# A change to a kernel

A Trainium2 kernel in Tile. Each change is traced through the code before it is run; then its result is given, and at the end why.

## The inputs

From the reference program:

~~~python
D_MODEL = 1024
BATCH = 1
SEQ = 512
DEPTH = 2
DEC_BATCH = 1
DEC_SEQ = 256
PAST_LEN = 128
HEAD_DIM = 64
A_WIDTH = D_MODEL // 2
A_HEADS = A_WIDTH // HEAD_DIM
B_WIDTH = D_MODEL - A_WIDTH
IN_AB = 3 * A_WIDTH + 3 * B_WIDTH
DILATED_BRANCHES = ((128, 1), (512, 4), (2048, 16))
CONV_WIDTH = 3
ROPE_THETA = 500000.0
ROPE_DIM = HEAD_DIM // 4
RWKV_HEAD = 64
RWKV_HEADS = D_MODEL // RWKV_HEAD
DECAY_LORA = 64
AAA_LORA = 64
GATE_LORA = 128
GN_EPS = 64e-5
N_MEM = 256
CA_HEADS = 4
CA_HEAD_DIM = D_MODEL // CA_HEADS
FF_RAW = -(-8 * D_MODEL // 3)
D_FF = -(-FF_RAW // 256) * 256
N_EVEN = (DEPTH + 1) // 2
N_ODD = DEPTH // 2
RMS_EPS = 1e-6
NEG_INF = -1e30
kernel_name = 'hybrid_dilated_conv_rwkv7_encoder'
~~~

The reference program's inputs, by name, type and shape:

~~~text
x_prompt: float32 [1, 512, 1024]
x_sample: float32 [1, 256, 1024]
mem_prompt: float32 [1, 256, 1024]
mem_sample: float32 [1, 256, 1024]
norm_mix: float32 [2, 1024]
norm_cross: float32 [2, 1024]
norm_mem: float32 [2, 1024]
norm_ffn: float32 [2, 1024]
norm_final: float32 [1024]
ab_w_in: float32 [1, 1024, 3072]
ab_w_out: float32 [1, 1024, 1024]
ab_conv: float32 [1, 3, 512]
rw_mu: float32 [1, 6, 1024]
rw_wr: float32 [1, 1024, 1024]
rw_wk: float32 [1, 1024, 1024]
rw_wv: float32 [1, 1024, 1024]
rw_wo: float32 [1, 1024, 1024]
rw_w0: float32 [1, 2, 1024]
rw_w1: float32 [1, 2, 1024, 64]
rw_w2: float32 [1, 2, 64, 1024]
rw_a0: float32 [1, 2, 1024]
rw_a1: float32 [1, 2, 1024, 64]
rw_a2: float32 [1, 2, 64, 1024]
rw_g1: float32 [1, 1024, 128]
rw_g2: float32 [1, 128, 1024]
rw_kk: float32 [1, 1024]
rw_ka: float32 [1, 1024]
rw_rk: float32 [1, 16, 64]
rw_lnx_w: float32 [1, 1024]
rw_lnx_b: float32 [1, 1024]
ca_wq: float32 [2, 1024, 1024]
ca_wkv: float32 [2, 1024, 2048]
ca_wo: float32 [2, 1024, 1024]
ffn_wgu: float32 [2, 1024, 5632]
ffn_wdown: float32 [2, 2816, 1024]
~~~

## The kernel

This version passes the check below. Parts that the changes do not touch are left out, as marked.

~~~python
from contextlib import ExitStack, contextmanager
import concourse.bass as bass
import concourse.tile as tile
from concourse import mybir
from concourse.masks import make_identity
F32 = mybir.dt.float32
F32R = mybir.dt.float32r
I32 = mybir.dt.int32
AF = mybir.ActivationFunctionType
OP = mybir.AluOpType
AX = mybir.AxisListType
PSUM = bass.MemoryType.PSUM
D = 1024
KT = 8
SP, SS = 512, 256
T = SP + SS
SEQS = ((0, SP), (SP, T))
NMEM = 256
DFF = 2816
RMS_EPS = 1e-6
class Net:
    def __init__(self, ctx, tc, a, xs=None):
        self.ctx, self.tc, self.nc, self.a = ctx, tc, tc.nc, a
# ... lines 24 to 47 stand in the diff
    def consts(self):
        nc, a = self.nc, self.a
        self.ident = self.cst.tile([128, 128], F32, name="ident")
        make_identity(nc, self.ident)
        self.ones = self.cst.tile([128, 128], F32, name="ones")
        nc.vector.memset(self.ones, 1.0)
        rows, self.col = [], {}
        for n in ("norm_mix", "norm_cross", "norm_mem", "norm_ffn", "norm_final", "rw_mu", "rw_w0", "rw_a0",
                  "rw_kk", "rw_ka", "rw_rk", "rw_lnx_w", "rw_lnx_b", "ab_conv"):
# ... lines 57 to 63 left out
            self.col[n] = len(rows)
            rows += [(n, r)] + [None] * (r - 1)
        n_rows = len(rows)
        self.par = self.cst.tile([128, n_rows], F32, name="par")
        for t0 in range(0, n_rows, 128):
            n = min(128, n_rows - t0)
            stage = self.tp.tile([128, 128], F32, name="pstage", bufs=1)
            for i, rr in enumerate(rows):
                if rr is None:
# ... lines 73 to 78 left out
                flat = bass.AP(tensor=f.tensor, offset=f.offset + (lo - i) * 128, ap=[[128, hi - lo], [1, 128]])
                nc.sync.dma_start(stage[lo - t0:hi - t0, :], flat)
            ps = self.psm.tile([128, 128], F32, name="sm")
            nc.tensor.transpose(ps[:, :n], stage[:n, :], self.ident[:n, :n])
            nc.vector.tensor_copy(self.par[:, t0:t0 + n], ps[:, :n])
    def p(self, name, i, m):
        c = self.col[name] + i * 8 + m
        return self.par[:, c:c + 1]
    def load_x(self, srcs):
        nc = self.nc
        for src, (s0, s1) in zip(srcs, SEQS):
            for t0 in range(s0, s1, 128):
                st = self.ph.tile([128, D], F32, name="xstage", bufs=3)
                nc.sync.dma_start(st, src[t0 - s0:t0 - s0 + 128, :])
                for h in range(2):
                    ps = self.psm.tile([128, 4, 128], F32, name="sm")
                    for i in range(4):
                        nc.tensor.transpose(ps[:, i, :], st[:, (4 * h + i) * 128:(4 * h + i + 1) * 128], self.ident)
                    for i in range(4):
                        nc.any.tensor_copy(self.x[4 * h + i][:, t0:t0 + 128], ps[:, i, :])
    def rsqrt(self, v, n, eps, scale):
        nc = self.nc
        w = self.tp.tile([128, 16], F32, name="rs_w")
        nc.vector.tensor_scalar(w[:, :n], v, scale, eps, op0=OP.mult, op1=OP.add)
        return self.rsqrt_of(w, n)
    def rsqrt_of(self, w, n):
        nc = self.nc
        y = self.tp.tile([128, 16], F32, name="rs_y")
        t = self.tp.tile([128, 16], F32, name="rs_t")
        b = self.tp.tile([128, 16], I32, name="rs_b")
        nc.vector.tensor_single_scalar(b[:, :n], w[:, :n].bitcast(I32), 1, op=OP.arith_shift_right)
        nc.vector.tensor_scalar(y[:, :n].bitcast(I32), b[:, :n], -1.0, float(0x5f3759df), op0=OP.mult, op1=OP.add)
        for _ in range(4):
            nc.vector.tensor_mul(t[:, :n], y[:, :n], y[:, :n])
            nc.vector.scalar_tensor_tensor(t[:, :n], t[:, :n], -0.5, w[:, :n], op0=OP.mult, op1=OP.mult)
            nc.vector.scalar_tensor_tensor(y[:, :n], t[:, :n], 1.5, y[:, :n], op0=OP.add, op1=OP.mult)
# ... lines 115 to 121 stand in the diff
            nc.tensor.transpose(ps[:, t * 128:(t + 1) * 128], bc[:, t, :], self.ident)
        r = self.nrm.tile([128, T], F32, name="rstd", bufs=2)
        nc.scalar.copy(r[:, :n * 128], ps[:, :n * 128])
        return r
    def rstd(self, acc, n=6):
        nc = self.nc
        ps = self.psm.tile([128, 8], F32, name="sm")
# ... lines 129 to 132 left out
    def split(self, src, g=None, n=T, tag="xs", bufs=16):
        nc = self.nc
        pool = self.xsp if tag == "xs" else self.ph
        hi = pool.tile([128, T], F32R, name=tag, bufs=bufs)
        lo = pool.tile([128, T], F32R, name=tag, bufs=bufs)
        if g is None:
            nc.scalar.copy(hi[:, :n], src)
            nc.vector.tensor_sub(lo[:, :n], src, hi[:, :n].bitcast(F32))
        else:
            nc.scalar.activation(hi[:, :n], src, AF.Copy, scale=g)
            nc.vector.scalar_tensor_tensor(lo[:, :n], src, g, hi[:, :n].bitcast(F32), op0=OP.mult, op1=OP.subtract)
        return hi[:, :n], lo[:, :n]
    def norm_in(self, name, l):
        nc = self.nc
# ... lines 147 to 153 stand in the diff
            else:
                nc.scalar.activation(sq, self.x[m], AF.Square)
                nc.vector.tensor_add(acc, acc, sq)
        return out, self.rstd(acc)
    def wcols(self, w, r0, nk, c0, n):
        nc = self.nc
# ... lines 160 to 166 left out
    def wsplit(self, raw, nk, g, cw):
        nc = self.nc
        for j in range(0, g, cw):
# ... lines 170 to 172 left out
            nc.scalar.copy(hi[:, :, :m], raw[:, :, j:j + m])
# ... lines 174 to 176 left out
    def mm(self, ps, w, xs, start=True, stop=True, seqs=SEQS):
        nc = self.nc
        hi, lo = w
        n = len(xs)
        for k in range(n):
            xh, xl = xs[k]
            wh, wl = hi[:, k, :], lo[:, k, :]
            for s0, s1 in seqs:
                nc.tensor.matmul(ps[:, s0:s1], lhsT=wh, rhs=xh[:, s0:s1], start=start and k == 0, stop=False)
                nc.tensor.matmul(ps[:, s0:s1], lhsT=wh, rhs=xl[:, s0:s1], start=False, stop=False)
                nc.tensor.matmul(ps[:, s0:s1], lhsT=wl, rhs=xh[:, s0:s1], start=False, stop=stop and k == n - 1)
    def ffn(self, l):
        nc = self.nc
        xs, rstd = self.norm_in("norm_ffn", l)
        gu, dn = self.a["ffn_wgu"][l], self.a["ffn_wdown"][l]
        for h0, h1 in ((0, 8), (8, 16), (16, 22)):
            hid = []
            for j in range(h0, h1, 2):
                wg = self.wcols(gu, 0, 8, j * 128, 256)
                wu = self.wcols(gu, 0, 8, DFF + j * 128, 256)
# ... lines 197 to 209 stand in the diff
                    hid.append(self.split(u, tag="hid", bufs=16))
            for m, w in enumerate(self.wcols(dn, h0 * 128, h1 - h0, 0, D)):
                ps = self.pmm.tile([128, T], F32, name="mm")
                self.mm(ps, w, hid)
                nc.vector.tensor_add(self.x[m], self.x[m], ps)
    def mem_kv(self, l):
        nc, a = self.nc, self.a
        ss = self.tp.tile([128, 4], F32, name="mss")
        st = []
        for t in range(4):
            st.append(self.mst.tile([128, D], F32, name="mst", bufs=4))
            nc.sync.dma_start(st[t], a[("mem_prompt", "mem_sample")[t // 2]][(t % 2) * 128:(t % 2) * 128 + 128, :])
            sq = self.mst.tile([128, D], F32, name="msq", bufs=1)
            nc.scalar.activation(sq, st[t], AF.Square, accum_out=ss[:, t:t + 1])
# ... lines 224 to 227 left out
        for m in range(KT):
            ps = self.psm.tile([128, 512], F32, name="sm")
            for t in range(4):
                nc.tensor.transpose(ps[:, t * 128:(t + 1) * 128], st[t][:, m * 128:(m + 1) * 128], self.ident)
            ms.append(self.split(ps, self.p("norm_mem", l, m), 512))
        K = self.kv.tile([128, KT, 512], F32, name="K")
        V = self.kv.tile([128, 4, D], F32, name="V")
        for m, w in enumerate(self.wcols(a["ca_wkv"][l], 0, 8, 0, 2 * D)):
            ps = self.pmm.tile([128, T], F32, name="mm")
            self.mm(ps, w, ms, seqs=((0, 512),))
            if m < KT:
# ... lines 239 to 245 stand in the diff
                nc.tensor.transpose(p2[:, t, :], v[:, t * 128:(t + 1) * 128], self.ident)
            nc.vector.tensor_copy(V[:, :, m * 128:(m + 1) * 128], p2)
        return K, V
    def ca(self, l, kv):
        nc, a = self.nc, self.a
        K, V = kv
        xs, rstd = self.norm_in("norm_cross", l)
        wq = self.wcols(a["ca_wq"][l], 0, 8, 0, D)
        for h in range(4):
            q = []
            for i in range(2):
                ps = self.pmm.tile([128, T], F32, name="mm")
                self.mm(ps, next(wq), xs)
                q.append(self.ph.tile([128, T], F32, name="q", bufs=3))
                nc.vector.tensor_mul(q[i], ps, rstd)
            pT = self.ph.tile([128, 2, T], F32, name="pT", bufs=1)
            for t2 in range(3):
                s = t2 // 2
                ps = self.psm.tile([128, 2, NMEM], F32, name="sm")
# ... lines 265 to 269 left out
                mx = self.tp.tile([128, 2], F32, name="mx")
                nc.vector.reduce_max(mx, ps, axis=AX.X, negate=True)
                nc.vector.tensor_scalar_mul(mx, mx, 1.0 / 16)
                p = self.ph.tile([128, 2, NMEM], F32, name="p", bufs=2)
                den = self.tp.tile([128, 2], F32, name="den")
                for i in range(2):
                    nc.scalar.activation(p[:, i], ps[:, i], AF.Exp, bias=mx[:, i:i + 1], scale=1.0 / 16,
# ... lines 277 to 280 left out
                p2 = self.psm.tile([128, 2, 2, 128], F32, name="sm")
                for i in range(2):
                    for f in range(2):
                        nc.tensor.transpose(p2[:, f, i, :], p[:, i, f * 128:(f + 1) * 128], self.ident)
                nc.scalar.copy(pT[:, :, t2 * 256:(t2 + 1) * 256], p2.rearrange("p f i t -> p f (i t)"))
            o = []
            for c in range(2):
                ps = self.pmm.tile([128, T], F32, name="mm")
                for s, (s0, s1) in enumerate(SEQS):
# ... lines 290 to 292 left out
                o.append(self.split(ps, tag="o", bufs=4))
            for m, w in enumerate(self.wcols(a["ca_wo"][l], h * 256, 2, 0, D)):
                ps = self.pmm.tile([128, T], F32, name="mm")
                self.mm(ps, w, o)
                nc.vector.tensor_add(self.x[m], self.x[m], ps)
    def mixer0_tables(self, pool):
# ... lines 299 to 307 left out
        ph = self.ph
# ... lines 309 to 315 left out
        for i, (win, dil) in enumerate(((128, 1), (512, 4), (2048, 16))):
# ... lines 317 to 328 left out
        nc.vector.tensor_scalar(self.mask, self.cnt, 0.0, -1e30, op0=OP.is_equal, op1=OP.mult)
    def mixer0(self):
        nc, a = self.nc, self.a
        w_in, w_out = a["ab_w_in"][0], a["ab_w_out"][0]
        rot, cnt, mask = self.rot, self.cnt, self.mask
        shuf = list(range(8, 16)) + list(range(8)) + list(range(16, 32))
        xs, rstd = self.norm_in("norm_mix", 0)
# ... lines 336 to 346 stand in the diff
            nc.vector.tensor_add(z, z, r)
            return z
        for p in range(4):
            k = rotary(proj(512 + p * 128, tag="qk", bufs=4))
            q = rotary(proj(p * 128, 0.125, tag="qk", bufs=4))
            v = proj(1024 + p * 128)
            V = self.ph.tile([128, 6, 128], F32, name="V0", bufs=2)
            for h in range(2):
                ps = self.psm.tile([128, 3, 128], F32, name="sm")
                for i in range(3):
                    nc.tensor.transpose(ps[:, i, :], v[:, (3 * h + i) * 128:(3 * h + i + 1) * 128], self.ident)
                nc.scalar.copy(V[:, 3 * h:3 * h + 3, :], ps)
            py = self.pmm.tile([128, T], F32, name="mm")
            for h in range(2):
                hs = slice(64 * h, 64 * h + 64)
                pts = [self.ph.tile([128, 4, 512], F32, name="pT0", bufs=1), self.ph.tile([128, 2, 256], F32, name="pT1", bufs=1)]
                for s, (s0, s1) in enumerate(SEQS):
                    n = s1 - s0
                    pT = pts[s]
                    for t in range(n // 128):
                        off = 384 - 128 * t
                        ps = self.psm.tile([128, 512], F32, name="sm")
                        nc.tensor.matmul(ps[:, :n], lhsT=q[hs, s0 + t * 128:s0 + t * 128 + 128], rhs=k[hs, s0:s1],
                                         start=True, stop=True)
                        e = self.ph.tile([128, 512], F32, name="e", bufs=3)
                        mx = self.tp.tile([128, 1], F32, name="mx0")
                        nc.vector.tensor_tensor_reduce(e[:, :n], ps[:, :n], mask[:, off:off + n], -1.0, 3e38,
                                                       OP.add, OP.min, mx)
                        nc.scalar.activation(e[:, :n], e[:, :n], AF.Exp, bias=mx, scale=-1.0)
                        den = self.tp.tile([128, 1], F32, name="den0")
                        nc.vector.tensor_tensor_reduce(e[:, :n], e[:, :n], cnt[:, off:off + n], 1.0, 0.0,
                                                       OP.mult, OP.add, den)
                        nc.vector.reciprocal(den, den)
                        nc.vector.tensor_scalar_mul(e[:, :n], e[:, :n], den)
                        p2 = self.psm.tile([128, 4, 128], F32, name="sm")
                        for i in range(n // 128):
                            nc.tensor.transpose(p2[:, i, :], e[:, i * 128:(i + 1) * 128], self.ident)
                        nc.scalar.copy(pT[:, :, t * 128:(t + 1) * 128], p2[:, :n // 128])
                    for i in range(n // 128):
                        nc.tensor.matmul(py[hs, s0:s1], lhsT=V[:, s0 // 128 + i, hs], rhs=pT[:, i, :],
                                         start=i == 0, stop=i == n // 128 - 1)
            ya = self.split(py, tag="y", bufs=8)
            cg = proj(2048 + p * 128)
            h = proj(2560 + p * 128)
            U = self.ph.tile([128, T + 4], F32, name="U")
            yb = proj(1536 + p * 128)
            for i, (s0, s1) in enumerate(SEQS):
                o = 1 + 2 * i
                nc.gpsimd.memset(U[:, s0 + o - 1:s0 + o], 0.0)
                nc.gpsimd.memset(U[:, s1 + o:s1 + o + 1], 0.0)
                nc.vector.tensor_mul(U[:, s0 + o:s1 + o], cg[:, s0:s1], h[:, s0:s1])
                nc.vector.tensor_scalar_mul(h[:, s0:s1], U[:, s0 + o:s1 + o], self.cw(1, p))
                nc.vector.scalar_tensor_tensor(h[:, s0:s1], U[:, s0 + o - 1:s1 + o - 1], self.cw(0, p), h[:, s0:s1],
                                               op0=OP.mult, op1=OP.add)
                nc.vector.scalar_tensor_tensor(h[:, s0:s1], U[:, s0 + o + 1:s1 + o + 1], self.cw(2, p), h[:, s0:s1],
                                               op0=OP.mult, op1=OP.add)
            nc.vector.tensor_mul(h, h, yb)
            ybs = self.split(h, tag="y", bufs=8)
            wa = self.wcols(w_out, p * 128, 1, 0, D)
            wb = self.wcols(w_out, 512 + p * 128, 1, 0, D)
            for m in range(KT):
                ps = self.pmm.tile([128, T], F32, name="mm")
# ... lines 409 to 414 left out
    def mixer1_tables(self, c):
# ... lines 416 to 418 left out
        self.tri = c.tile([128, 2, 128], F32, name="tri")
        for d in range(2):
            for r in range(2):
                for q in range(2):
                    strict = q == d
                    nc.vector.tensor_scalar(self.tri[64 * r:64 * r + 64, d, 64 * q:64 * q + 64],
# ... lines 425 to 438 left out
        self.ka = c.tile([128, 2, 8], F32, name="ka2")
        nc.vector.tensor_scalar(self.ka[:, 0, :], self.par[:, k0:k0 + 8], 0.5, None, op0=OP.mult)
        nc.vector.tensor_scalar(self.ka[:, 1, :], self.par[:, k0:k0 + 8], -0.5, 1.0, op0=OP.mult, op1=OP.add)
        self.half = c.tile([128, 4, 8], F32, name="half")
        for i, nm in enumerate(("rw_w0", "rw_a0")):
            k0 = self.col[nm]
            nc.vector.tensor_scalar(self.half[:, 2 * i:2 * i + 2, :].rearrange("p a b -> p (a b)"),
                                    self.par[:, k0:k0 + 16], 0.5, None, op0=OP.mult)
    def mixer1_proj(self, dram, lora):
        nc, a = self.nc, self.a
# ... lines 449 to 455 stand in the diff
                acc = self.nrm.tile([128, T], F32, name="acc", bufs=1)
                nc.scalar.activation(acc, self.x[m], AF.Square)
            else:
                nc.scalar.activation(sq, self.x[m], AF.Square)
                nc.vector.tensor_add(acc, acc, sq)
        rstd = self.rstd(acc)
        xn = []
        for m in range(KT):
            z = self.ph.tile([128, T + 4], F32, name=f"xn{m}")
            xn.append(z)
            for i, (s0, s1) in enumerate(SEQS):
# ... lines 467 to 469 left out
                n = z[:, s0 + o:s1 + o]
                nc.vector.scalar_tensor_tensor(n, self.x[m][:, s0:s1], self.p("norm_mix", 1, m), rstd[:, s0:s1],
                                               op0=OP.mult, op1=OP.mult)
                xx = self.x[m][:, s0:s1]
                nc.gpsimd.tensor_add(xx, z[:, s0 + o - 1:s1 + o - 1], z[:, s0 + o + 1:s1 + o + 1])
                nc.vector.scalar_tensor_tensor(xx, xx, 0.5, n, op0=OP.mult, op1=OP.subtract)
# ... lines 476 to 482 stand in the diff
                                                   xn[m][:, s0 + o:s1 + o], op0=OP.mult, op1=OP.add)
                out.append(self.split(t))
            return out
        def first(w, i):
            raw = self.wp.tile([128, KT, 128], F32, name="wraw", bufs=2)
            if len(w.shape) == 3:
# ... lines 489 to 492 left out
            ps = self.pmm.tile([128, T], F32, name="mm")
            self.mm(ps, next(self.wsplit(raw, KT, 128, 128)), mixed(i))
            return ps
        L = [lora.tile([128, T], F32, name=f"l{n}") for n in "wag"]
        nc.scalar.activation(L[2], first(a["rw_g1"][0], 5), AF.Tanh, scale=0.5)
        nc.vector.tensor_scalar(L[2], L[2], 0.5, 0.5, op0=OP.mult, op1=OP.add)
        nc.scalar.activation(L[0], first(a["rw_w1"][0], 1), AF.Tanh)
        nc.scalar.copy(L[1], first(a["rw_a1"][0], 4))
        rkv = {}
        for n, i, w in (("v", 3, "rw_wv"), ("k", 2, "rw_wk"), ("r", 0, "rw_wr")):
            xs = mixed(i)
# ... lines 504 to 510 stand in the diff
        return xsave, L, rkv
    def head_rsqrt(self, sq, eps, scale, clamp=None):
        nc = self.nc
        ps = self.psm.tile([128, 6, 2], F32, name="sm")
        for t in range(6):
            nc.tensor.matmul(ps[:, t, :], lhsT=sq[:, t * 128:(t + 1) * 128], rhs=self.blk[:, 0:128:64],
                             start=True, stop=True)
        w = self.tp.tile([128, 16], F32, name="rs_w")
        f = ps.rearrange("p t h -> p (t h)")
        if clamp is None:
            nc.vector.tensor_scalar(w[:, :12], f, scale, eps, op0=OP.mult, op1=OP.add)
# ... lines 522 to 547 stand in the diff
            cs = slice(128 * p, 128 * p + 128)
            for i, n in enumerate(("rw_w2", "rw_a2")):
# ... lines 550 to 569 stand in the diff
                        nc.tensor.matmul(ps[:, s0:s1], lhsT=w2[rows, i, :], rhs=L[i][rows, s0:s1], start=True, stop=True)
                    th = t6("th")
                    nc.scalar.activation(th[:, ::-1] if d else th, ps, AF.Tanh, scale=0.5, bias=self.half[:, 2 * i + d, p:p + 1])
                    return th
                rv = (lambda t: t[:, ::-1]) if d else (lambda t: t)
                sg = second(0)
# ... lines 576 to 600 stand in the diff
                BK.append(bk)
            nc.gpsimd.tensor_mul(ks, ks, r)
            rk = self.tp.tile([128, 128], F32, name="rk")
            nc.vector.tensor_scalar_mul(rk, self.blk, self.p("rw_rk", 0, p))
# ... lines 605 to 634 stand in the diff
            tmp = ph.tile([128, 256], F32, name="lt2", bufs=1)
# ... lines 636 to 676 stand in the diff
            for q, i in order:
                s = i + 8 * q
                cd = steps[s]
# ... lines 680 to 689 stand in the diff
                P = C[:, 0:256].rearrange("p (d v) -> p d v", d=2)
                U = C[:, 256:384]
# ... lines 692 to 738 stand in the diff
            y = t6("y")
            nc.scalar.copy(y, ps)
            ps = self.pmm.tile([128, T], F32, name="mm")
            for s0, s1 in SEQS:
                nc.tensor.matmul(ps[:, s0:s1], lhsT=self.blk, rhs=y[:, s0:s1], start=True, stop=True)
            nc.vector.scalar_tensor_tensor(y, ps, -1.0 / 64, y, op0=OP.mult, op1=OP.add)
            sq = t6("ysq")
# ... lines 746 to 760 stand in the diff
            ps = self.pmm.tile([128, T], F32, name="mm")
            self.mm(ps, w, z)
            nc.vector.tensor_add(self.x[m], self.x[m], ps)
# ... lines 764 to 780 stand in the diff
        for m in range(KT):
# ... lines 782 to 788 stand in the diff
        for m in range(KT):
            nc.vector.scalar_tensor_tensor(self.x[m], self.x[m], self.p("norm_final", 0, m), rstd, op0=OP.mult, op1=OP.mult)
    def store_x(self, outs):
        nc = self.nc
        for out, (s0, s1) in zip(outs, SEQS):
            for t0 in range(s0, s1, 128):
                st = self.ph.tile([128, D], F32, name="xstage", bufs=3)
                for h in range(2):
                    ps = self.psm.tile([128, 4, 128], F32, name="sm")
                    for i in range(4):
                        nc.tensor.transpose(ps[:, i, :], self.x[4 * h + i][:, t0:t0 + 128], self.ident)
                    nc.any.tensor_copy(st[:, h * 512:(h + 1) * 512], ps)
                nc.sync.dma_start(out[t0 - s0:t0 - s0 + 128, :], st)
def go(n, xs, ys, subs, final=False):
    with n.dense(), n.phase():
        n.load_x(xs)
    for l, sub in subs:
        if sub == "mix" and l == 0:
            with n.dense(), n.tc.tile_pool(name="m0c", bufs=1) as m0c:
# ... lines 808 to 813 left out
        elif sub == "ca":
            with n.dense(), n.tc.tile_pool(name="kv", bufs=1) as n.kv:
                with n.tc.tile_pool(name="mst", bufs=1) as n.mst:
                    kv = n.mem_kv(l)
                with n.phase():
                    n.ca(l, kv)
        elif sub == "ffn":
            with n.dense(), n.phase():
                n.ffn(l)
    with n.dense(), n.phase():
# ... lines 824 to 829 stand in the diff
    ang = inv[:, None] * np.arange(SP, dtype=np.float32)[None, :]
    rot = np.zeros((2, 128, SP), np.float32)
    rot[0] = 1.0
    for h in (0, 64):
        rot[0, h:h + 8] = rot[0, h + 8:h + 16] = np.cos(ang)
        rot[1, h:h + 8] = -np.sin(ang)
# ... lines 836 to 838 left out
def kernel(**inputs):
# ... lines 840 to 849 left out
    ys = [nc.dram_tensor(f"out_{i}_dram", (1, n, D), F32, kind="ExternalOutput").ap() for i, n in enumerate((SP, SS))]
# ... lines 851 to 854 left out
~~~

## The check

Each version is built for the chip and then run in the instruction-level simulator with its race detector on. The run must end, and the outputs must be finite and agree with the reference within bounds. A version can fail by a data race, a semaphore race, a deadlock, NaN or inf, wrong values, a read of memory that it has not written, or a refusal by the build. The simulator fills memory that was never written with NaN and refuses most reads of bytes that still belong to an earlier tile. Tile gives a tile its slot at its first write; tiles of one tag take their slots in the order in which the code first writes them, while other ready work may be reordered; a deadlock over slots is found when the kernel is built. The race detector takes semaphore waits and drains, with what follows from them, as order. Queue order serves between TensorE's matmuls and transposes, except in the row-tile case below; on another engine it does not order a compute instruction's write after an earlier compute instruction's read, whatever the distance. It also counts as data races, when nothing orders them, two engines on one PSUM bank and 32-partition quadrant, reads included; two matmuls from different row tiles of one tiling mode into one bank and quadrant; and two Pool instructions in which different Q7 cores both read or both write the same 16 partitions, the cores being counted from each operand's start partition. A wait on an engine's compute instruction covers its earlier compute instructions. Most reads of SBUF or PSUM bytes last written under another tensor's name are refused, padding included.

## Change 1, to the kernel above

~~~diff
--- before.py
+++ after.py
@@ -24,24 +24,34 @@
         nc = self.nc
         pool = lambda name, bufs=1, **kw: ctx.enter_context(tc.tile_pool(name=name, bufs=bufs, **kw))
         self.cst = pool("cst")
-        self.res = pool("res")
         self.tp = pool("tp", 2)
-        self.x = [self.res.tile([128, T], F32, name=f"x{m}") for m in range(KT)]
+        self.open_x()
         with self.dense():
             self.consts()
+    def big(self, name):
+        pool, n = self.bigs
+        return pool.tile([128, 12 * 65], F32, name=name, tag="t", bufs=n)[:, :T]
+    def open_x(self):
+        self.res = self.tc.tile_pool(name="res", bufs=1, side="right")
+        pool = self.res.__enter__()
+        self.x = [pool.tile([128, T], F32, name=f"x{m}") for m in range(KT)]
+    def close_x(self):
+        self.res.__exit__(None, None, None)
+        self.x = None
     @contextmanager
     def dense(self):
         with ExitStack() as c:
-            pool = lambda name, bufs=1, **kw: c.enter_context(self.tc.tile_pool(name=name, bufs=bufs, **kw))
+            pool = lambda name, bufs=1, **kw: c.enter_context(self.tc.tile_pool(name=name, bufs=bufs, reuse_waits="tile", **kw))
             self.wp = pool("wp", 2)
             self.xsp = pool("xsp")
             self.nrm = pool("nrm")
+            self.bigs = pool("bigs"), 6
             self.pmm = pool("pmm", 3, space=PSUM)
             self.psm = pool("psm", 2, space=PSUM)
             yield
     @contextmanager
     def phase(self, name="ph"):
-        with self.tc.tile_pool(name=name, bufs=1) as p:
+        with self.tc.tile_pool(name=name, bufs=1, reuse_waits="tile") as p:
             old, self.ph = getattr(self, "ph", None), p
             yield p
             self.ph = old
@@ -115,7 +125,7 @@
         return y
     def spread(self, y, n):
         nc = self.nc
-        bc = self.tp.tile([128, 6, 128], F32, name="bc", tag="t", bufs=6)
+        bc = self.big("bc").rearrange("p (t c) -> p t c", t=6)
         nc.vector.tensor_copy(bc[:, :n], y[:, :n].unsqueeze(2).to_broadcast([128, n, 128]))
         ps = self.pmm.tile([128, T], F32, name="mm")
         for t in range(n):
@@ -147,7 +157,7 @@
         out, acc = [], None
         for m in range(KT):
             out.append(self.split(self.x[m], self.p(name, l, m)))
-            sq = self.tp.tile([128, T], F32, name="sq", tag="t", bufs=6)
+            sq = self.big("sq")
             if acc is None:
                 acc = self.nrm.tile([128, T], F32, name="acc", bufs=1)
                 nc.scalar.activation(acc, self.x[m], AF.Square)
@@ -197,13 +207,13 @@
                 for i in range(2):
                     pg = self.pmm.tile([128, T], F32, name="mm")
                     self.mm(pg, next(wg), xs)
-                    g = self.tp.tile([128, T], F32, name="g", tag="t", bufs=6)
+                    g = self.big("g")
                     nc.vector.tensor_mul(g, pg, rstd)
-                    th = self.tp.tile([128, T], F32, name="th", tag="t", bufs=6)
+                    th = self.big("th")
                     nc.scalar.activation(th, g, AF.Tanh, scale=0.5)
                     pu = self.pmm.tile([128, T], F32, name="mm")
                     self.mm(pu, next(wu), xs)
-                    u = self.tp.tile([128, T], F32, name="u", tag="t", bufs=6)
+                    u = self.big("u")
                     nc.vector.scalar_tensor_tensor(u, pu, 0.5, rstd, op0=OP.mult, op1=OP.mult)
                     nc.vector.tensor_mul(u, u, g)
                     nc.vector.scalar_tensor_tensor(u, th, 1.0, u, op0=OP.add, op1=OP.mult)
@@ -239,7 +249,7 @@
                 nc.scalar.copy(K[:, m, :], ps[:, :512])
                 continue
             m -= KT
-            v = self.tp.tile([128, 512], F32, name="vT", tag="t", bufs=6)
+            v = self.big("vT")[:, :512]
             nc.scalar.copy(v, ps[:, :512])
             p2 = self.psm.tile([128, 4, 128], F32, name="sm")
             for t in range(4):
@@ -336,11 +346,11 @@
         def proj(col, scale=1.0, tag="t", bufs=6):
             ps = self.pmm.tile([128, T], F32, name="mm")
             self.mm(ps, next(self.wcols(w_in, 0, 8, col, 128)), xs)
-            z = (self.tp if tag == "t" else self.ph).tile([128, T], F32, name="z", tag=tag, bufs=bufs)
+            z = self.big("z") if tag == "t" else self.ph.tile([128, T], F32, name="z", tag=tag, bufs=bufs)
             nc.vector.scalar_tensor_tensor(z, ps, scale, rstd, op0=OP.mult, op1=OP.mult)
             return z
         def rotary(z):
-            r = self.tp.tile([128, T], F32, name="r", tag="t", bufs=6)
+            r = self.big("r")
             nc.vector.stream_shuffle(r, z, shuf)
             nc.vector.tensor_mul(r, r, rot[1])
             nc.gpsimd.tensor_mul(z, z, rot[0])
@@ -449,7 +459,7 @@
         acc = None
         xsave = []
         for m in range(KT):
-            sq = self.tp.tile([128, T], F32, name="sq", tag="t", bufs=6)
+            sq = self.big("sq")
             xsave.append(dram.tile([128, T], F32, name=f"xsave{m}"))
             nc.sync.dma_start(xsave[m], self.x[m])
             if acc is None:
@@ -476,7 +486,7 @@
         def mixed(i):
             out = []
             for m in range(KT):
-                t = self.tp.tile([128, T], F32, name="xi", tag="t", bufs=6)
+                t = self.big("xi")
                 for j, (s0, s1) in enumerate(SEQS):
                     o = 1 + 2 * j
                     nc.vector.scalar_tensor_tensor(t[:, s0:s1], self.x[m][:, s0:s1], self.p("rw_mu", i, m),
@@ -504,7 +514,7 @@
             for m, wc in enumerate(self.wcols(a[w][0], 0, 8, 0, D)):
                 ps = self.pmm.tile([128, T], F32, name="mm")
                 self.mm(ps, wc, xs)
-                t = self.tp.tile([128, T], F32, name="pt", tag="t", bufs=6)
+                t = self.big("pt")
                 nc.scalar.copy(t, ps)
                 rkv[n, m] = dram.tile([128, T], F32, name=f"{n}{m}")
                 nc.sync.dma_start(rkv[n, m], t)
@@ -522,26 +532,34 @@
         else:
             nc.vector.tensor_scalar(w[:, :12], f, clamp, None, op0=OP.max)
         y = self.rsqrt_of(w, 12)
-        bc = self.tp.tile([128, 6, 2, 64], F32, name="bc2", tag="t", bufs=6)
+        bc = self.big("bc2").rearrange("p (t h c) -> p t h c", t=6, h=2)
         nc.vector.tensor_copy(bc, y[:, :12].rearrange("p (t h) -> p t h", h=2).unsqueeze(3).to_broadcast([128, 6, 2, 64]))
         out = self.pmm.tile([128, T], F32, name="mm")
         for t in range(6):
             nc.tensor.transpose(out[:, t * 128:(t + 1) * 128], bc[:, t].rearrange("p h c -> p (h c)"), self.ident)
         return out
-    def mixer1_scan(self, L, rkv):
+    def mixer1_scan(self, L, rkv, zs):
         nc, a, ph = self.nc, self.a, self.ph
         KAPPA = 0.6065306597126334
         NC_ = 12
-        t6 = lambda name: self.tp.tile([128, T], F32, name=name, tag="t", bufs=6)
+        self.bigs = ph, 8
+        t6 = self.big
         c12 = lambda t: t.rearrange("p (c t) -> p c t", c=NC_)
-        S = {}
+        flat = lambda t: t.rearrange("p a t -> p (a t)")
+        lohi = [slice(0, 64), slice(64, 128)]
+        steps = [(s, s + 4) if s < 8 else (s, s - 8) for s in range(NC_)]
+        X_ = [ph.tile([128, 24, 64], F32, name=f"Xinv{i}") for i in range(2)]
+        XL = ph.tile([128, 32, 32], F32, name="XL")
+        nc.vector.memset(XL, 0.0)
+        for X in X_:
+            nc.vector.memset(X, 0.0)
         for p in range(KT):
             io = {}
             for n in ("k", "r"):
                 io[n] = ph.tile([128, T], F32, name="io" + n, bufs=1)
                 nc.sync.dma_start(io[n], rkv[n, p])
             k, r = io["k"], io["r"]
-            v2 = ph.tile([128, NC_, 2, 64], F32, name="v2", bufs=1)
+            v2 = ph.tile([128, NC_, 2, 64], F32, name="v2", bufs=2)
             v = v2[:, :, 1, :]
             nc.sync.dma_start(v, c12(rkv["v", p]))
             w2 = ph.tile([128, 3, 128], F32, name="w2r", bufs=2)
@@ -550,20 +568,20 @@
                 for d in range(2):
                     nc.sync.dma_start(w2[64 * d:64 * d + 64, i, :], a[n][0, d][:, cs])
             nc.sync.dma_start(w2[:, 2, :], a["rw_g2"][0][:, cs])
-            nc.gpsimd.tensor_copy(v2[:, 0:8, 0, :], v[:, 0:8, :][:, ::-1, ::-1])
-            nc.gpsimd.tensor_copy(v2[:, 8:12, 0, :], v[:, 8:12, :][:, ::-1, ::-1])
+            nc.scalar.copy(v2[:, 0:8, 0, :], v[:, 0:8, :][:, ::-1, ::-1])
+            nc.scalar.copy(v2[:, 8:12, 0, :], v[:, 8:12, :][:, ::-1, ::-1])
             kk = t6("kk")
             nc.scalar.activation(kk, k, AF.Copy, scale=self.p("rw_kk", 0, p))
             sq = t6("kksq")
             nc.scalar.activation(sq, kk, AF.Square)
             rn = self.head_rsqrt(sq, 0.0, 1.0, 1e-24)
-            kkn = ph.tile([128, T], F32, name="kkn", bufs=1)
-            nc.vector.tensor_mul(kkn, kk, rn)
+            nkk = t6("nkk")
+            nc.vector.scalar_tensor_tensor(nkk, kk, -1.0, rn, op0=OP.mult, op1=OP.mult)
             AR, BK = [], []
             dec = ph.tile([128, 2, NC_], F32, name="dec", bufs=2)
-            ks = ph.tile([128, T], F32, name="ks", bufs=1)
+            ks = None
             for d in range(2):
-                rows = slice(64 * d, 64 * d + 64)
+                rows = lohi[d]
                 def second(i):
                     ps = self.pmm.tile([128, T], F32, name="mm")
                     for s0, s1 in SEQS:
@@ -576,25 +594,25 @@
                 nc.vector.tensor_scalar(sg, sg, 0.5, 0.5, op0=OP.mult, op1=OP.add)
                 cu = t6("cu")
                 nc.vector.tensor_tensor_scan(cu, self.head0.rearrange("p c t -> p (c t)"), sg, 0.0, OP.mult, OP.add)
-                E = ph.tile([128, NC_, 65], F32, name="E", bufs=1)
-                nc.gpsimd.memset(E[:, :, 0:1], 1.0)
+                E = ph.tile([128, NC_ * 65], F32, name="E", tag="t", bufs=8).rearrange("p (c t) -> p c t", c=NC_)
+                nc.vector.memset(E[:, :, 0:1], 1.0)
                 nc.scalar.activation(E[:, :, 1:65], c12(cu), AF.Exp, scale=-KAPPA)
                 Ei = t6("Ei")
                 nc.scalar.activation(Ei, cu, AF.Exp, scale=KAPPA)
-                nc.gpsimd.tensor_copy(dec[:, d, :], E[:, :, 64])
+                nc.vector.tensor_copy(dec[:, d, :], E[:, :, 64])
                 ar = ph.tile([128, NC_, 2, 64], F32, name=f"ar{d}", bufs=2)
                 bk = ph.tile([128, NC_, 2, 64], F32, name=f"bk{d}", bufs=1)
-                nc.vector.scalar_tensor_tensor(ar[:, :, d, :], c12(rv(kkn)), -1.0, E[:, :, 0:64], op0=OP.mult, op1=OP.mult)
+                nc.gpsimd.tensor_mul(ar[:, :, d, :], c12(rv(nkk)), E[:, :, 0:64])
                 nc.gpsimd.tensor_mul(ar[:, :, 1 - d, :], c12(rv(r)), E[:, :, 1:65])
                 th = second(1)
                 ka = t6("kka")
-                nc.vector.scalar_tensor_tensor(ka, th, 1.0, rv(kkn), op0=OP.add, op1=OP.mult)
-                nc.vector.scalar_tensor_tensor(bk[:, :, d, :], c12(ka), 0.5, c12(Ei), op0=OP.mult, op1=OP.mult)
-                nc.vector.tensor_scalar(th, th, self.ka[:, 0, p:p + 1], self.ka[:, 1, p:p + 1], op0=OP.mult, op1=OP.add)
-                nc.gpsimd.tensor_mul(th, th, rv(k))
+                nc.vector.scalar_tensor_tensor(ka, th, 1.0, rv(nkk), op0=OP.add, op1=OP.mult)
+                nc.vector.scalar_tensor_tensor(bk[:, :, d, :], c12(ka), -0.5, c12(Ei), op0=OP.mult, op1=OP.mult)
+                nc.scalar.activation(th, th, AF.Identity, scale=self.ka[:, 0, p:p + 1], bias=self.ka[:, 1, p:p + 1])
+                nc.vector.tensor_mul(th, th, rv(k))
                 nc.vector.tensor_mul(bk[:, :, 1 - d, :], c12(th), c12(Ei))
                 if d == 0:
-                    nc.gpsimd.tensor_copy(ks, th)
+                    ks = th
                 else:
                     nc.gpsimd.tensor_add(ks, ks, th[:, ::-1])
                 AR.append(ar)
@@ -605,30 +623,34 @@
             ps = self.pmm.tile([128, T], F32, name="mm")
             for s0, s1 in SEQS:
                 nc.tensor.matmul(ps[:, s0:s1], lhsT=rk, rhs=ks[:, s0:s1], start=True, stop=True)
-            bv = ph.tile([128, T], F32, name="bv", bufs=1)
+            bv = ph.tile([128, T], F32, name="bv", bufs=2)
             nc.vector.tensor_mul(c12(bv), c12(ps), v)
-            G, BT = [], []
-            steps = [(s, s + 4) if s < 8 else (s, s - 8) for s in range(NC_)]
-            XL = ph.tile([128, 32, 32], F32, name="XL", bufs=1)
-            nc.gpsimd.memset(XL[:, 24:32, :], 0.0)
+            Gp = ph.tile([128, 8, 2, 2, 128], F32, name="Gp", bufs=2)
+            Gs = ph.tile([128, 4, 2, 2, 128], F32, name="Gs", bufs=1)
+            G = [Gp[:, s] for s in range(8)] + [Gs[:, s] for s in range(4)]
             for s, cd in enumerate(steps):
-                ps = self.pg.tile([128, 2, 4, 128], F32, name="pg")
                 for h in range(2):
+                    ps = self.pg.tile([128, 2, 128], F32, name="pg")
                     for d in range(2):
-                        hs = slice(64 * h, 64 * h + 64)
-                        nc.tensor.matmul(ps[:, h, d, :], lhsT=BK[d][hs, cd[d]].rearrange("p a t -> p (a t)"),
-                                         rhs=AR[d][hs, cd[d]].rearrange("p a t -> p (a t)"), start=True, stop=True)
-                for d in range(2):
-                    nc.tensor.transpose(ps[:, 0, 2 + d, :], BK[d][:, cd[d]].rearrange("p a t -> p (a t)"), self.ident)
-                g = ph.tile([128, 2, 2, 128], F32, name="G", bufs=14)
-                nc.vector.tensor_mul(g, ps[:, :, 0:2, :], self.tri.unsqueeze(1).to_broadcast([128, 2, 2, 128]))
-                G.append(g)
-                for q in range(4):
-                    d, f = q // 2, (q % 2) * 32
-                    qs = slice(32 * q, 32 * q + 32)
-                    nc.gpsimd.tensor_copy(XL[qs, 2 * s:2 * s + 2, :], g[qs, :, d, 64 * d + f:64 * d + f + 32])
-                bt = ph.tile([128, 2, 128], F32, name="BT", bufs=13)
-                nc.scalar.copy(bt, ps[:, 0, 2:4, :])
+                        nc.tensor.matmul(ps[:, d, :], lhsT=flat(BK[d][lohi[h], cd[d]]), rhs=flat(AR[d][lohi[h], cd[d]]),
+                                         start=True, stop=True)
+                    nc.vector.tensor_mul(G[s][:, h], ps, self.tri)
+            for q in range(4):
+                d, f = q // 2, (q % 2) * 32
+                qs = slice(32 * q, 32 * q + 32)
+                for g, u, n in ((Gp, 0, 8), (Gs, 16, 4)):
+                    nc.scalar.copy(XL[qs, u:u + 2 * n, :].rearrange("p (s h) i -> p s h i", h=2),
+                                   g[qs, :, :, d, 64 * d + f:64 * d + f + 32])
+            BT = []
+            for d in range(2):
+                nc.gpsimd.tensor_mul(BK[d].rearrange("p c a t -> p c (a t)"), BK[d].rearrange("p c a t -> p c (a t)"),
+                                     dec[:, d, :].unsqueeze(2).to_broadcast([128, NC_, 128]))
+            for s, cd in enumerate(steps):
+                ps = self.psm.tile([128, 2, 128], F32, name="sm")
+                for d in range(2):
+                    nc.tensor.transpose(ps[:, d, :], flat(BK[d][:, cd[d]]), self.ident)
+                bt = ph.tile([128, 2, 128], F32, name="BT", bufs=16)
+                nc.scalar.copy(bt, ps)
                 BT.append(bt)
             ln = ph.tile([128, 32, 32], F32, name="lane", bufs=1)
             nc.vector.transpose(ln, XL.rearrange("p u i -> p i u"))
@@ -636,41 +658,37 @@
             for j in range(1, 31):
                 n = 31 - j
                 m = tmp[:, :n * j].rearrange("p (i c) -> p i c", c=j)
-                e = nc.vector
-                e.tensor_mul(m, ln[:, j + 1:, j:j + 1].to_broadcast([128, n, j]), ln[:, j:j + 1, 0:j].to_broadcast([128, n, j]))
-                e.tensor_add(ln[:, j + 1:, 0:j], ln[:, j + 1:, 0:j], m)
-            nc.gpsimd.memset(ln.rearrange("p i j -> p (i j)")[:, 0:1024:33], 1.0)
-            X = ph.tile([128, 24, 64], F32, name="X", bufs=2)
+                nc.vector.tensor_mul(m, ln[:, j + 1:, j:j + 1].to_broadcast([128, n, j]), ln[:, j:j + 1, 0:j].to_broadcast([128, n, j]))
+                nc.vector.tensor_add(ln[:, j + 1:, 0:j], ln[:, j + 1:, 0:j], m)
+            nc.vector.memset(ln.rearrange("p i j -> p (i j)")[:, 0:1024:33], 1.0)
+            X = X_[p % 2]
             X1 = ph.tile([128, 32, 32], F32, name="X1", bufs=1)
             xt = XL
             nc.vector.transpose(xt.rearrange("p u i -> p i u"), ln)
             nc.vector.transpose(X1.rearrange("p u j -> p j u"), ln.rearrange("p i j -> p j i"))
             for q in range(4):
                 qs, f = slice(32 * q, 32 * q + 32), (q % 2) * 32
-                nc.gpsimd.tensor_copy(X[qs, 0:24, f:f + 32], xt[qs, 0:24, :])
-                if f:
-                    nc.gpsimd.memset(X[qs, 0:24, 0:32], 0.0)
-            Y = ph.tile([128, 24, 32], F32, name="Y", bufs=1)
+                nc.vector.tensor_copy(X[qs, :, f:f + 32], xt[qs, 0:24, :])
+            Y = ln[:, 0:24, :]
+            quart = lambda d, i: slice(64 * d + 32 * i, 64 * d + 32 * i + 32)
             ps = self.pmm.tile([128, 24, 32], F32, name="mm")
             for s in range(NC_):
                 for d in range(2):
-                    q0, q1 = slice(64 * d, 64 * d + 32), slice(64 * d + 32, 64 * d + 64)
                     for h in range(2):
-                        nc.tensor.matmul(ps[q1, 2 * s + h, :], lhsT=G[s][q0, h, d, 64 * d + 32:64 * d + 64], rhs=X1[q0, 2 * s + h, :],
-                                         start=True, stop=True, tile_position=(64 * d, 64 * d + 32))
+                        nc.tensor.matmul(ps[quart(d, 1), 2 * s + h, :], lhsT=G[s][quart(d, 0), h, d, quart(d, 1)],
+                                         rhs=X1[quart(d, 0), 2 * s + h, :], start=True, stop=True,
+                                         tile_position=(64 * d, 64 * d + 32))
             for d in range(2):
-                q1 = slice(64 * d + 32, 64 * d + 64)
-                nc.scalar.copy(Y[q1], ps[q1])
+                nc.scalar.copy(Y[quart(d, 1)], ps[quart(d, 1)])
             ps = self.pmm.tile([128, 24, 32], F32, name="mm")
             for s in range(NC_):
                 for d in range(2):
-                    q0, q1 = slice(64 * d, 64 * d + 32), slice(64 * d + 32, 64 * d + 64)
                     for h in range(2):
-                        nc.tensor.matmul(ps[q0, 2 * s + h, :], lhsT=Y[q1, 2 * s + h, :], rhs=xt[q1, 2 * s + h, :],
-                                         start=True, stop=True, tile_position=(64 * d + 32, 64 * d))
+                        nc.tensor.matmul(ps[quart(d, 0), 2 * s + h, :], lhsT=Y[quart(d, 1), 2 * s + h, :],
+                                         rhs=xt[quart(d, 1), 2 * s + h, :], start=True, stop=True,
+                                         tile_position=(64 * d + 32, 64 * d))
             for d in range(2):
-                q0 = slice(64 * d, 64 * d + 32)
-                nc.scalar.copy(X[q0, 0:24, 32:64], ps[q0])
+                nc.scalar.copy(X[quart(d, 0), :, 32:64], ps[quart(d, 0)])
             yt = ph.tile([128, NC_, 128], F32, name="yt", bufs=1)
             order = [(q, i) for i in range(8) for q in ((0, 1) if i < 4 else (0,))]
             st = [None, None]
@@ -680,10 +698,9 @@
                 g, bt = G[s], BT[s]
                 uv = ph.tile([128, 2, 128], F32, name="UV", bufs=4)
                 ps = self.psm.tile([128, 128], F32, name="sm")
-                nc.tensor.transpose(ps, v2[:, s].rearrange("p a t -> p (a t)"), self.ident)
-                for d in range(2):
-                    vr = slice(64 - 64 * d, 128 - 64 * d)
-                    nc.scalar.copy(uv[vr, d, :], ps[vr, :])
+                nc.tensor.transpose(ps, flat(v2[:, s]), self.ident)
+                for d in range(2):
+                    nc.scalar.copy(uv[lohi[1 - d], d, :], ps[lohi[1 - d], :])
                 last = i == (7, 3)[q]
                 S0 = st[q]
                 C = self.pc.tile([128, 512], F32, name="C")
@@ -692,47 +709,41 @@
                 Sp = C[:, 384:512].rearrange("p (d v) -> p d v", d=2)
                 def mm(o, lhsT, rhs, start=False):
                     nc.tensor.matmul(o, lhsT=lhsT, rhs=rhs, start=start, stop=False, skip_group_check=True)
+                for d in range(2):
+                    for h in range(2):
+                        mm(P[lohi[d], d, lohi[h]], g[lohi[1 - d], h, d, lohi[d]], uv[lohi[1 - d], d, lohi[h]], h == 0)
                 if S0 is not None:
                     for d in range(2):
-                        mm(P[:, d, :], AR[d][:, cd[d]].rearrange("p a t -> p (a t)"), S0[:, d, :], d == 0)
-                a_ = [slice(0, 64), slice(64, 128)]
-                for d in range(2):
-                    kr, tr = a_[1 - d], a_[d]
+                        mm(P[:, d, :], flat(AR[d][:, cd[d]]), S0[:, d, :])
+                R = ph.tile([128, 128], F32, name="R", bufs=3)
+                nc.scalar.copy(R[lohi[0]], P[lohi[0], 0, :])
+                nc.vector.tensor_copy(R[lohi[1]], P[lohi[1], 1, :])
+                for d in range(2):
                     for h in range(2):
-                        hs = a_[h]
-                        mm(P[tr, d, hs], g[kr, h, d, tr], uv[kr, d, hs], S0 is None and h == 0)
-                R = ph.tile([128, 128], F32, name="R", bufs=3)
-                for d in range(2):
-                    nc.scalar.copy(R[a_[d]], P[a_[d], d, :])
-                for d in range(2):
+                        mm(U[lohi[d], lohi[h]], X[lohi[d], 2 * s + h, :], R[lohi[d], lohi[h]])
+                nc.scalar.copy(uv[lohi[0], 0, :], U[lohi[0]])
+                nc.vector.tensor_copy(uv[lohi[1], 1, :], U[lohi[1]])
+                if not last:
                     for h in range(2):
-                        mm(U[a_[d], a_[h]], X[a_[d], 2 * s + h, :], R[a_[d], a_[h]])
-                for d in range(2):
-                    nc.scalar.copy(uv[a_[d], d, :], U[a_[d]])
-                if not last:
-                    for d in range(2):
-                        for h in range(2):
-                            mm(Sp[a_[h], d, :], bt[:, d, a_[h]], uv[:, d, a_[h]])
+                        for d in range(2):
+                            mm(Sp[lohi[h], d, :], bt[:, d, lohi[h]], uv[:, d, lohi[h]])
                     S1 = ph.tile([128, 2, 128], F32, name="S", bufs=4)
                     if S0 is None:
                         nc.gpsimd.memset(S1, 0.0)
+                        for h in range(2):
+                            nc.vector.tensor_copy(S1[lohi[h], :, lohi[h]], Sp[lohi[h]])
                     else:
                         for d in range(2):
-                            nc.gpsimd.tensor_scalar_mul(S1[:, d, :], S0[:, d, :], dec[:, d, cd[d]:cd[d] + 1])
-                    for d in range(2):
+                            nc.gpsimd.tensor_mul(S1[:, d, :], S0[:, d, :], dec[:, d, cd[d]:cd[d] + 1].to_broadcast([128, 128]))
                         for h in range(2):
-                            o = S1[a_[h], d, a_[h]]
-                            nc.vector.scalar_tensor_tensor(o, Sp[a_[h], d, :], dec[a_[h], d, cd[d]:cd[d] + 1], o,
-                                                           op0=OP.mult, op1=OP.add)
+                            nc.vector.tensor_add(S1[lohi[h], :, lohi[h]], S1[lohi[h], :, lohi[h]], Sp[lohi[h]])
                     st[q] = S1
                 for d in range(2):
-                    tr = a_[1 - d]
                     for h in range(2):
-                        mm(P[tr, d, a_[h]], g[:, h, d, tr], uv[:, d, a_[h]])
-                for d in range(2):
-                    tr = a_[1 - d]
+                        mm(P[lohi[1 - d], d, lohi[h]], g[:, h, d, lohi[1 - d]], uv[:, d, lohi[h]])
+                for d in range(2):
                     nat = cd[0] if d == 0 else 11 - cd[1]
-                    nc.scalar.copy(yt[tr, nat, :], P[tr, d, :])
+                    nc.scalar.copy(yt[lohi[1 - d], nat, :], P[lohi[1 - d], d, :])
             ps = self.pmm.tile([128, T], F32, name="mm")
             for c in range(NC_):
                 nc.tensor.matmul(ps[:, 64 * c:64 * c + 64], lhsT=yt[:, c, :], rhs=self.fold, start=True, stop=True)
@@ -746,15 +757,20 @@
             nc.scalar.activation(sq, y, AF.Square)
             rn = self.head_rsqrt(sq, 64e-5, 1.0 / 64)
             nc.vector.tensor_mul(y, y, rn)
-            nc.vector.tensor_scalar(y, y, self.p("rw_lnx_w", 0, p), self.p("rw_lnx_b", 0, p), op0=OP.mult, op1=OP.add)
+            nc.scalar.activation(y, y, AF.Identity, scale=self.p("rw_lnx_w", 0, p), bias=self.p("rw_lnx_b", 0, p))
             nc.gpsimd.tensor_add(y, y, bv)
             ps = self.pmm.tile([128, T], F32, name="mm")
             for s0, s1 in SEQS:
                 nc.tensor.matmul(ps[:, s0:s1], lhsT=w2[:, 2, :], rhs=L[2][:, s0:s1], start=True, stop=True)
-            nc.vector.tensor_mul(self.x[p], y, ps)
-    def mixer1_out(self, xsave):
-        nc = self.nc
-        z = [self.split(self.x[m]) for m in range(KT)]
+            nc.vector.tensor_mul(y, y, ps)
+            nc.sync.dma_start(zs[p], y)
+    def mixer1_out(self, xsave, zs):
+        nc = self.nc
+        z = []
+        for m in range(KT):
+            t = self.big("zt")
+            nc.sync.dma_start(t, zs[m])
+            z.append(self.split(t))
         for m in range(KT):
             nc.sync.dma_start(self.x[m], xsave[m])
         for m, w in enumerate(self.wcols(self.a["rw_wo"][0], 0, 8, 0, D)):
@@ -764,17 +780,20 @@
     def mixer1(self):
         tc = self.tc
         with tc.tile_pool(name="spill", bufs=1, space=bass.MemoryType.DRAM) as dram:
+            zs = [dram.tile([128, T], F32, name=f"zs{m}") for m in range(KT)]
             with tc.tile_pool(name="lora", bufs=1) as lora:
                 self.mixer1_tables(lora)
                 with self.dense(), self.phase():
                     xsave, L, rkv = self.mixer1_proj(dram, lora)
+                self.close_x()
                 with ExitStack() as c:
-                    pool = lambda name, bufs: c.enter_context(tc.tile_pool(name=name, bufs=bufs, space=PSUM))
-                    self.pmm, self.psm, self.pc, self.pg = pool("pw", 1), pool("ps2", 1), pool("pc", 3), pool("pgp", 1)
+                    pool = lambda name, bufs: c.enter_context(tc.tile_pool(name=name, bufs=bufs, space=PSUM, reuse_waits="tile"))
+                    self.pmm, self.psm, self.pc, self.pg = pool("pw", 1), pool("ps2", 1), pool("pc", 3), pool("pgp", 2)
                     with self.phase():
-                        self.mixer1_scan(L, rkv)
+                        self.mixer1_scan(L, rkv, zs)
+                self.open_x()
             with self.dense():
-                self.mixer1_out(xsave)
+                self.mixer1_out(xsave, zs)
     def final_norm(self):
         nc = self.nc
         acc = self.nrm.tile([128, T], F32, name="acc", bufs=1)
@@ -782,7 +801,7 @@
             if m == 0:
                 nc.scalar.activation(acc, self.x[m], AF.Square)
             else:
-                sq = self.tp.tile([128, T], F32, name="sq", tag="t", bufs=6)
+                sq = self.big("sq")
                 nc.scalar.activation(sq, self.x[m], AF.Square)
                 nc.vector.tensor_add(acc, acc, sq)
         rstd = self.rstd(acc)
@@ -824,6 +843,7 @@
         if final:
             n.final_norm()
         n.store_x(ys)
+    n.close_x()
 def shape_constants():
     import numpy as np
     inv = (np.float32(500000.0) ** (np.float32(-2.0) * np.arange(8, dtype=np.float32) / np.float32(16))).astype(np.float32)
~~~

### Trace

1. Hunks in order.
 - `open_x`/`close_x` put x0..x7 in a right-side pool `res`; `big` gives tag "t" tiles of 12*65 F32, cut to 768, from `self.bigs`.
 - `dense` and `phase` pools take `reuse_waits="tile"`; `bigs` has 6 slots.
 - `spread`, `norm_in`, `ffn`, `mem_kv`, `proj`, `rotary`, `mixed`, `rkv`, `final_norm`: tag "t" moves from `tp` to `big`.
 - Scan: `self.bigs = ph, 8`; persistent `X_` and `XL`; `nkk` replaces `kkn`; `E` and `ks` join tag "t".
 - G becomes `Gp`/`Gs`; `pg` is one bank, per h; BK is scaled by `dec` before the BT transposes; `Y` aliases `ln`.
 - Chunk loop: g matmuls precede the S0 matmuls; R and uv copies split over ScalarE and VectorE; S1 update simplified.
 - Output goes through DRAM `zs`; x is closed for the scan and reopened.

2. Tag "t" outside the scan. 3120 bytes pad to 3136, so 6*3136 = 18816 bytes against 6*3072 = 18432, 384 bytes more. Each user writes the columns that it reads: `spread` fills `bc[:, :n]` and transposes only t < n; vT fills 512 and reads 512. The 12 spare elements are never read.

3. Tag "t" in the scan: can 8 slots lock up? First writes per p: kk, kksq, bc2, nkk; for each d sg, cu, E, Ei, th, kka; then y, ysq, bc2. nkk lives to kka of d=1, ks (th of d=0) to the `rk` matmul. At kka of d=1 the live ones are at most nkk, ks, sg, cu, E, Ei, th, kka = 8, with sg already dead after the scan instruction. Slots come from a free pool, so a long-lived nkk does not block a particular turn. The count fits.

4. Sign algebra. nkk = -kk*rn. ar = nkk*E equals the old kkn*-1*E. bk = (th+1)*nkk*-0.5*Ei equals the old positive form. `th*ka0+ka1` is now an Identity ACTIVATE with [128,1] scale and bias, legal as func(scale*in+bias). ks is th of d=0: bk reads it before the gpsimd add modifies it, a tracked WAR.

5. PSUM banks in the scan: pw 768 F32 = 2 banks, ps2 1, pc 3, pgp 2 of 1 KiB = 2 banks. Total 8. Each pg tile holds only one h, hence one row tile (rows 64h); h=0 and h=1 are two tiles, so two banks. No cross-row-tile pair shares a bank unordered, since slot reuse waits for the VectorE reader.

6. G and XL indices. `Gp[:, s]` for s 0..7, `Gs[:, s-8]` for 8..11. XL rows: (Gp, 0, 8) covers u 0..15, (Gs, 16, 4) covers u 16..23, with u = 2s+h. Same as the old 2s:2s+2. Output and input both [32, n, 2, 32].

7. XL rows 24..31 were cleared each p; now once. After p=0, does the transpose back leave something bad? In `ln` these rows are partitions 24..31 of each quadrant, all zero; the elimination leaves zero and the diagonal memset writes 1, so XL[:, 24:32] becomes identity. At p=1 the lanes are independent per partition: for j=1 the products use `ln[j, 0:j]` = 0, and so up to j=30. Identity stays identity, finite, and only `xt[qs, 0:24]` is consumed. Harmless, also at p=7.

8. `X_`: zero once. Per p, quarters with f=32 write columns 32:64, those with f=0 write 0:32, and the scalar copy writes 32:64 of quart(d,0). Columns 0:32 of the f=32 quarters are never written after the memset, so they stay 0. Alternation p%2 only separates readers. Y = ln[:, 0:24]: quart(d,1) is written after both transposes read ln; the same tile, so tracked; the matmuls read just quart(d,1).

9. Inverse matmuls: d=0 row 0 into quadrant 1, d=1 row 64 into quadrant 3; the second product uses rows 32 and 96 into quadrants 0 and 2. Distinct quadrants per bank.

10. BK scaling. BT[s] transposes BK[d][:, cd[d]] times dec[:, d, cd[d]]; partitions are channels, so Sp[channel, v] carries the decay that the old `scalar_tensor_tensor` applied. The G matmuls read unscaled BK, emitted earlier, WAR tracked. All Pool operands start at partition 0 with 128 partitions, so each core stays on its own 16. No Pool operand is in PSUM.

11. has_written in C. The Trainium skill's PSUM page says `first_mm` clears the bank over the written quadrants. d=0,h=0 start clears quadrants 0-1 and writes P[0:64,0,0:64]; h=1 overwrites on clear bits. d=1 does the same in quadrants 2-3. S0 matmul for d=0: partitions 0..63 add onto g's result; partitions 64..127 of those columns have clear bits and overwrite. d=1 mirrored. U and Sp find clear bits. With S0 None, the last mm into P[lohi[1-d], d] overwrites. Later starts do not occur in this tile. Values hold for the first trip (q=0,i=0), a middle one, and i=7, where Sp is skipped.

12. Row tiles in C: g for d=0 runs rows 64..127 into quadrants 0-1; U for d=0 runs rows 0..63 into the same quadrants. Is this ordered? U reads R[lohi[0]], whose scalar copy reads P[lohi[0]] after g and S0. PE waits for that copy. For d=1 the VectorE copy of R plays the same part. g of d=0 and d=1 use different quadrants. S0 matmuls span all rows, another mode.

13. ScalarE and VectorE split the reads of C by quadrants, 0-1 against 2-3, for R and for uv. The S1 adds take one PSUM input and one SBUF input; Tile serialises engines on one bank.

14. uv coverage: v halves fill lohi[1-d], U fills lohi[d], both before Sp and the full-row g matmul. S1: memset then diagonal blocks, or S0*dec for all 128 columns and then add. Off-diagonal blocks stay 0. BT live 12 of 16, S at most 3 or so of 4.

15. Space in the scan, per partition, before padding: t 24960, X_ 12288, XL 4096, io 6144, v2 12288, w2r 3072, dec 192, ar 24576, bk 12288, bv 6144, Gp 32768, Gs 8192, BT 16384, lane 4096, lt2 1024, X1 4096, yt 6144, UV 4096, R 1536, S 4096: 188480. lora holds 9216 in L, plus tri, ka2 and half and tables in left-out lines, about 14300 if head0 is 3072. cst and tp add about 4 KB. Roughly 207000 against about 212,800. The exact total cannot be formed, as some tables are not printed; x's 24576 bytes are gone by `close_x`, which is what makes it fit.

16. x lifetime. xsave is DMAed before x is changed; the scan no longer touches self.x; `zs[p]` is stored from y, loaded in mixer1_out into "zt" and split into 16 xs slots (8*2). New x tiles are written by `dma_start(self.x[m], xsave[m])` before the adds read them. res is on the right, so closing it under the open lora pool keeps stack order.

17. Weighing: no fault was found. The riskiest new accesses are the reordered start flags in C, closed by `h == 0` for each d clearing its own quadrants before the S0 matmuls, and XL's stale rows, closed by step 7. What remains is the tight space of step 15 and the behaviour of `reuse_waits="tile"`. The forecast is a pass.

Verdict before the run: it passes the check (chance of passing: 77 in 100).

### Result

The version passed the check.

## Why change 1 passed

A near version deadlocked:

~~~text
DeadlockException: Deadlock detected!
Tile v2_13360 (needed by I-13361, InstDMACopy from kernel.py::564) is waiting for a slot of tag 'v2' (without tag= or offset=, a tile's tag is its name) of pool 'ph' (bufs=2); all of that tag's slots are held by v2_11486, v2_12423.
Tile w2r_13362 (needed by I-13363, InstDMACopy from kernel.py::569) is waiting for a slot of tag 'w2r' (without tag= or offset=, a tile's tag is its name) of pool 'ph' (bufs=2); all of that tag's slots are held by w2r_11488, w2r_12425.
[cut]
~~~

From that version to this one:

~~~diff
--- before.py
+++ after.py
@@ -549,5 +549,5 @@
         lohi = [slice(0, 64), slice(64, 128)]
         steps = [(s, s + 4) if s < 8 else (s, s - 8) for s in range(NC_)]
-        X_ = [ph.tile([128, 24, 64], F32, name=f"X{i}") for i in range(2)]
+        X_ = [ph.tile([128, 24, 64], F32, name=f"Xinv{i}") for i in range(2)]
         XL = ph.tile([128, 32, 32], F32, name="XL")
         nc.vector.memset(XL, 0.0)
~~~

The two inverse buffers must stay allocated across values of `p`: both are cleared before the loop, and `X = X_[p % 2]` uses the second at p = 1, 3, 5, 7. Inside the loop stands `X1 = ph.tile([128, 32, 32], F32, name="X1", bufs=1)`. With `name=f"Xinv{i}"` the tags are Xinv0 and Xinv1, apart from X1.

The near version's `name=f"X{i}"` made the second buffer X1. The rule is in the message: without tag= or offset=, a tile's tag is its name. The two kinds of tile then shared one slot. The memset of the persistent one took it, and its release waits for its last access at p = 7. The loop's X1 of p = 0 must be written before that, so the wait closes a cycle.

The printed entries are downstream. v2 and w2r have two slots each, likely held by p = 0 and p = 1, whose later readers stand behind the blocked inverse, so the tiles of p = 2 wait. The X1 entry is not printed and likely lies in the cut part. The name is the only line that differs, which ties the deadlock to it.

On a chip. No chip run of this version is shown, and a pass in the simulator leaves that open.

The trace in hindsight. The forecast was right. No step decided the case on the real risk: step 8 followed the contents of `X_` and step 3 the eight slots of tag "t", but neither compared the tag names of the persistent tiles with the loop's `X1`. Step 15 even lists X_ and X1 as separate allocations, without saying why they are. Its sum of 188480 recounts correctly; its total of about 207000 rests on left-out tables. "S at most 3 or so of 4" in step 14 is a guess. The pass settles these doubts for the build: the space fits, the slots suffice and `reuse_waits="tile"` is accepted. It also settles the start flags of step 11 for the simulator.

To carry over. When a change adds tiles that live across a loop under generated names, expand every name and compare it with the names used in the same pool inside the loop. Without tag= or offset=, an equal name in one pool is an equal tag, and with bufs=1 the persistent tile holds the only slot.
